# Network of gated, state-space, attention and feed-forward blocks ending in mixture-of-experts

A Trainium2 kernel in Tile, and a series of changes to it. Each change is traced through the code, then its result is given.

The kernel runs 256 tokens through mixing, attention, state-space and dense feed-forward parts, then through `Moe`, which has eight experts of `NFB` = 7 blocks each. `load_w` brings weights into `raw` tiles and splits them into `wh` and `wl` halves, and the tensor engine accumulates three products per tile in PSUM. In `Moe`, `unit` transposes activations into `z` and prefetches some weights, `gather` builds `xgh` and `xgl` for two experts at a time, `down` works one block behind `hidden`, and `finish` adds each expert's result into `acc`, which is the tile `z`. `late_slots` runs under `If(r > 128)`, after which `stats` and `apply` normalise `acc` and store it. Dependencies tracked per tile order the engines, and pools such as `big` (9 slots), `wp` (4 per tag) and `nab` (2) bound how many tiles are live.

## The kernel

This version passes the check below. Parts that the changes do not touch are left out, as marked.

~~~python
import math
from contextlib import ExitStack
import numpy as np
import concourse.bass as bass
import concourse.tile as tile
from concourse import mybir
from concourse._compat import with_exitstack
from concourse.bass import ds
F32 = mybir.dt.float32
F32R = mybir.dt.float32r
BF = mybir.dt.bfloat16
I32 = mybir.dt.int32
AF = mybir.ActivationFunctionType
OP = mybir.AluOpType
AX = mybir.AxisListType
PSUM = bass.MemoryType.PSUM
DRAM = bass.MemoryType.DRAM
T = 256
NEG = -1e30
ALPHA = 4.0 ** 0.25
NFB = 7
VEC = ["mix_norm_g", "xattn_norm_g", "mem_norm_g", "ffn_norm_g", "final_norm_g",
# ... lines 23 to 25 left out
VCOL = {n: 8 * i for i, n in enumerate(VEC)}
@with_exitstack
def tile_net(ctx: ExitStack, tc: tile.TileContext, A):
    nc = tc.nc
    V, S, G, TE = nc.vector, nc.scalar, nc.gpsimd, nc.tensor
    tt, stt, tsc = V.tensor_tensor, V.scalar_tensor_tensor, V.tensor_scalar
    act = S.activation
    const = ctx.enter_context(tc.tile_pool(name="const", bufs=1))
    rawp = ctx.enter_context(tc.tile_pool(name="raw", bufs=4))
    wp = ctx.enter_context(tc.tile_pool(name="wp", bufs=4))
    big = ctx.enter_context(tc.tile_pool(name="big", bufs=9))
    sm = ctx.enter_context(tc.tile_pool(name="sm", bufs=2))
    ps_mm = ctx.enter_context(tc.tile_pool(name="ps_mm", bufs=4, space=PSUM))
    ps_sc = ctx.enter_context(tc.tile_pool(name="ps_sc", bufs=2, space=PSUM))
    ps_tr = ctx.enter_context(tc.tile_pool(name="ps_tr", bufs=2, space=PSUM))
    dram = ctx.enter_context(tc.tile_pool(name="dram", bufs=1, space=DRAM))
    def bigt(name, shape=(128, 8, 256), dt=F32):
        return big.tile(list(shape), dt, tag="big", name=name)
    vec = const.tile([128, 8 * len(VEC)], F32, name="vec")
    G.dma_start(vec, A["vec"])
    def col(name, k):
        return vec[:, VCOL[name] + k:VCOL[name] + k + 1]
    jp = const.tile([128, 128], I32, name="jp")
    G.iota(jp, pattern=[[1, 128]], base=0, channel_multiplier=-1)
    ident = const.tile([128, 128], F32, name="ident")
    tsc(ident, jp, 0.0, None, op0=OP.is_equal)
    ones = const.tile([128, 128], F32, name="ones")
    V.memset(ones, 1.0)
    nmean = const.tile([128, 128], F32, name="nmean")
    V.memset(nmean, -1.0 / 1024.0)
    def split(h, l, src, scale=None):
        if scale is None:
            act(h, src, AF.Copy)
            tt(l, src, h.bitcast(F32), op=OP.subtract)
        else:
            act(h, src, AF.Copy, scale=scale)
            stt(l, src, scale, h.bitcast(F32), op0=OP.mult, op1=OP.subtract)
    def load_w(ap, kt, cw, pool_cols=0, raw=None):
        n = kt * cw // 2
        if raw is None:
            raw = rawp.tile([128, 2048], F32, tag="raw", name="raw")
            nc.sync.dma_start(raw[:, :2 * n], ap)
        out = []
        for i in range(2):
            h = wp.tile([128, 1024], F32R, tag="wh", name="wh")
            l = wp.tile([128, 1024], F32R, tag="wl", name="wl")
            r = raw[:, i * n:(i + 1) * n]
            act(h[:, :n], r, AF.Copy)
            m = n - pool_cols
            tt(l[:, :m], r[:, :m], h[:, :m].bitcast(F32), op=OP.subtract)
            if pool_cols:
                G.tensor_tensor(out=l[:, m:n], in0=r[:, m:], in1=h[:, m:n].bitcast(F32), op=OP.subtract)
            out.append(tuple(t[:, :n].rearrange("p (k c) -> p k c", c=cw) for t in (h, l)))
        return out
    def cm_unit(w, x, kt, k0=0, out=None, start=True, stop=True):
        xh, xl = x
        no = w[0][0].shape[2] // 128
        if out is None:
            out = [ps_mm.tile([128, 2, 256], F32, tag="mm", name="mm") for _ in range((no + 1) // 2)]
# ... lines 85 to 94 left out
    def tm_unit(w, x, kt):
        xh, xl = x
        out = ps_mm.tile([128, 2, 256], F32, tag="mm", name="mm")
# ... lines 98 to 107 left out
    def rsqrt(v, n):
        h = sm.tile([128, 16], F32, tag="rq", name="rq", bufs=6)[:, :n]
        y = sm.tile([128, 16], F32, tag="rq", name="rq", bufs=6)[:, :n]
        a = sm.tile([128, 16], F32, tag="rq", name="rq", bufs=6)[:, :n]
# ... lines 112 to 119 left out
    def tok_sums(acc):
        p = ps_tr.tile([128, 512], F32, tag="tr", name="tsum")
        for t in range(2):
            TE.matmul(p[:, t:t + 1], acc[:, t * 128:(t + 1) * 128], ones[:, 0:1], start=t == 0,
                      stop=True, skip_group_check=True)
        return p
    def bcast_tok(r):
        d = sm.tile([128, 2, 128], F32, tag="diag", name="diag", bufs=1)
        p = ps_tr.tile([128, 512], F32, tag="tr", name="bc")
        for t in range(2):
            tsc(d[:, t], ident, r[:, t:t + 1], None, op0=OP.mult)
            TE.matmul(p[:, t * 128:(t + 1) * 128], ones, d[:, t], start=t == 0, stop=True,
                      skip_group_check=True)
        return p[:, :256]
    def rs_of(acc, eps):
        p = tok_sums(acc)
        v = sm.tile([128, 2], F32, tag="var", name="var")
        tsc(v, p[:, 0:2], 1.0 / 1024.0, eps, op0=OP.mult, op1=OP.add)
        return rsqrt(v, 2)
    def over2(ap):
        return ap[:, None, :].to_broadcast([128, 2, 256])
    def square_acc(acc, chunk, c, eng=V):
        sq = sm.tile([128, 2, 256], F32, tag="t2", name="sq", bufs=6)
        act(sq, chunk, AF.Square)
        if c == 0:
            eng.tensor_tensor(out=acc, in0=sq[:, 0], in1=sq[:, 1], op=OP.add)
        else:
            for j in range(2):
                eng.tensor_tensor(out=acc, in0=acc, in1=sq[:, j], op=OP.add)
    def acc_tile():
        return sm.tile([128, 256], F32, tag="acc", name="acc", bufs=3)
    def rms_full(src, gname):
# ... lines 152 to 156 left out
        for c in range(4):
            n = sm.tile([128, 2, 256], F32, tag="t2", name="nrm", bufs=6)
# ... lines 159 to 163 left out
    class Residual:
        def __init__(self, h, gname):
            self.h, self.g = h, gname
            self.acc = acc_tile()
            self.xh, self.xl = bigt("xh", dt=F32R), bigt("xl", dt=F32R)
        def unit(self, c, p):
            ch = self.h[:, 2 * c:2 * c + 2]
            tt(ch, ch, p, op=OP.add)
            for k in (2 * c, 2 * c + 1):
                split(self.xh[:, k], self.xl[:, k], self.h[:, k], col(self.g, k))
            square_acc(self.acc, ch, c, G)
        def finish(self):
            self.rs = rs_of(self.acc, 1e-6)
            pb = bcast_tok(self.rs)
            self.rsB = sm.tile([128, 256], F32, tag="rsB", name="rsB", bufs=1)
            act(self.rsB, pb, AF.Copy)
    class Norm:
        def __init__(self, z, g, b):
            self.z, self.g, self.b = z, g, b
            self.acc = acc_tile()
            self.eh, self.el = bigt("eh", (128, 8, 258), F32R), bigt("el", (128, 8, 258), F32R)
            for i, n in enumerate((g, b)):
                v = vec[:, VCOL[n]:VCOL[n] + 8]
                act(self.eh[:, :, 256 + i], v, AF.Copy)
                tt(self.el[:, :, 256 + i], v, self.eh[:, :, 256 + i].bitcast(F32), op=OP.subtract)
        def unit(self, c):
            z = self.z
            for k in (2 * c, 2 * c + 1):
                split(self.eh[:, k, :256], self.el[:, k, :256], z[:, k], col(self.g, k))
            if c == 0:
                tt(self.acc, z[:, 0], z[:, 1], op=OP.add)
            else:
                for k in (2 * c, 2 * c + 1):
                    tt(self.acc, self.acc, z[:, k], op=OP.add)
        def center(self, pre=None):
            z, self.pre = self.z, pre
            pm = ps_tr.tile([128, 512], F32, tag="tr", name="mean")[:, :256]
            TE.matmul(pm, nmean, self.acc, start=True, stop=True)
            self.nmu = const2.tile([128, 256], F32, tag="nmu", name="nmu", bufs=1)
# ... lines 203 to 209 left out
        def finish(self, eps=1e-5):
            z, p, pre = self.z, self.sums, self.pre
            v = sm.tile([128, 2], F32, tag="var", name="var")
            if pre is None:
                tsc(v, p[:, 0:2], 1.0 / 1024.0, eps, op0=OP.mult, op1=OP.add)
                rs = rsqrt(v, 2)
            else:
                r2 = sm.tile([128, 2], F32, tag="r2", name="r2")
                tt(r2, pre, pre, op=OP.mult)
                stt(v, p[:, 0:2], 1.0 / 1024.0, r2, op0=OP.mult, op1=OP.mult)
                tsc(v, v, eps, None, op0=OP.add)
                rs = rsqrt(v, 2)
                tt(rs, rs, pre, op=OP.mult)
            pb = bcast_tok(rs)
            self.rsB = sm.tile([128, 256], F32, tag="rsB", name="rsB", bufs=1)
            act(self.rsB, pb, AF.Copy)
            self.xh, self.xl = bigt("xh", dt=F32R), bigt("xl", dt=F32R)
            for k in range(8):
                b = col(self.b, k)
                stt(z[:, k], z[:, k], col(self.g, k), pb, op0=OP.mult, op1=OP.mult)
                act(self.xh[:, k], z[:, k], AF.Identity, bias=b)
                stt(self.xl[:, k], z[:, k], b, self.xh[:, k].bitcast(F32), op0=OP.add, op1=OP.subtract)
                G.tensor_scalar(z[:, k], z[:, k], b, None, op0=OP.add)
            return self.xh, self.xl
        def early(self, w, dst):
            out = [ps_mm.tile([128, 512], F32, tag="mm", name="mm") for _ in range(2)]
# ... lines 236 to 241 left out
            c = const2.tile([128, 2, 2], F32, tag="wgb", name="wgb", bufs=8)
# ... lines 243 to 246 left out
        def settle(self, dst, c):
            for o in range(2):
                stt(dst[:, o], self.nmu, c[:, o, 0:1], dst[:, o], op0=OP.mult, op1=OP.add)
            tt(dst, dst, over2(self.rsB), op=OP.mult)
    def transpose4(srcs):
        p = ps_tr.tile([128, 4, 128], F32, tag="tr", name="tp")
        for i, s in enumerate(srcs):
            TE.transpose(p[:, i, :], s, ident)
        return p
# ... lines 256 to 269 left out
    zs = sm.tile([128, 2, 4], F32, tag="zs", name="zs", bufs=1)
# ... lines 271 to 283 left out
    mu = sm.tile([128, 2], F32, tag="mu", name="mu")
    V.tensor_reduce(out=mu, in_=zs, op=OP.add, axis=AX.X)
    tsc(mu, mu, 1.0 / 1024.0, None, op0=OP.mult)
    ss = sm.tile([128, 2], F32, tag="var", name="ss")
    ss2 = sm.tile([128, 2, 2], F32, tag="var4", name="ss2")
    for t in range(2):
        tsc(zv[:, t], zv[:, t], mu[:, t:t + 1], None, op0=OP.subtract)
        for q in range(2):
            junk = sm.tile([128, 512], F32, tag="t2", name="junk", bufs=6)
# ... lines 293 to 300 left out
    for c in range(4):
        p = cm_unit(load_w(w_in[2 + c], 8, 256), n, 8)[0]
        act(zu[:, 2 * c:2 * c + 2], p, AF.Gelu_apprx_tanh)
        step()
    def gate(i, nm):
        dst = bigt(nm)
        for c in range(4):
            p = cm_unit(load_w(w_in[10 + 4 * i + c], 8, 256), n, 8)[0]
            act(dst[:, 2 * c:2 * c + 2], p, AF.Tanh, scale=0.5)
            step()
        return dst
    yh, yl = bigt("yh", dt=F32R), bigt("yl", dt=F32R)
    for t in range(2):
        for q in range(2):
            p = ps_sc.tile([128, 4, 128], F32, tag="sc", name="sgu")
# ... lines 316 to 319 left out
            y = sm.tile([128, 4, 128], F32, tag="t2", name="sguy", bufs=6)
# ... lines 321 to 352 left out
    for i in range(2):
        a = sm.tile([128, 2, 256], F32, tag="t2", name="glu", bufs=6)
# ... lines 355 to 364 left out
    for u in range(2):
        ps = cm_unit(load_w(A["w_proj_a"][u], 4, 512), (ah, al), 4)
        for i in range(2):
            c = 2 * u + i
            y = sm.tile([128, 2, 256], F32, tag="t2", name="pa", bufs=6)
# ... lines 370 to 382 left out
    for t in range(2):
        for q in range(2):
            p = ps_sc.tile([128, 2, 256], F32, tag="sc", name="xs")
# ... lines 386 to 390 left out
            mx = sm.tile([128, 2], F32, tag="mx", name="mx")
            den = sm.tile([128, 2], F32, tag="den", name="den")
            V.tensor_reduce(out=mx, in_=p, op=OP.max, axis=AX.X)
            tsc(mx, mx, -1.0 / 16.0, None, op0=OP.mult)
            e = sm.tile([128, 2, 256], F32, tag="t2", name="xe", bufs=6)
# ... lines 396 to 405 left out
    for hd in range(4):
        p = ps_sc.tile([128, 2, 256], F32, tag="sc", name="xo")
# ... lines 408 to 417 left out
    const2 = ctx.enter_context(tc.tile_pool(name="const2", bufs=1))
    cosT = const2.tile([128, 256], F32, name="cosT")
    sinT = const2.tile([128, 256], F32, name="sinT")
    perm = const2.tile([128, 128], F32, name="perm")
    swm = const2.tile([128, 2, 256], F32, name="swm")
    nam = const2.tile([128, 64], F32, name="nam")
    sink = const2.tile([128, 2, 8], F32, name="sink")
# ... lines 425 to 427 left out
    hb = const2.tile([128, 2, 16], F32, name="hb")
    tsc(hb.rearrange("p a b -> p (a b)"), vec[:, VCOL["b_gate_2.0a"]:VCOL["b_gate_2.0a"] + 32], 0.5, None,
        op0=OP.mult)
    def dense_ffn(wg, wu, wd1, wd2, x, rsB, finish, nrm=None):
# ... lines 432 to 442 left out
        for c in range(11):
# ... lines 444 to 447 left out
            g = sm.tile([128, 2, 256], F32, tag="t2", name="fg", bufs=6)
            u = sm.tile([128, 2, 256], F32, tag="t2", name="fu", bufs=6)
# ... lines 450 to 476 left out
    def ffn1_fin(c, p):
        if c == 0:
            norms.append(Norm(h, "emb_ln_g_2", "emb_ln_b_2"))
        ch = h[:, 2 * c:2 * c + 2]
        tt(ch, ch, p, op=OP.add)
        square_acc(acc_sq, ch, c, G)
        for k in (2 * c, 2 * c + 1):
            act(h[:, k], h[:, k], AF.Copy, scale=col("final_norm_g", k))
        norms[0].unit(c)
    dense_ffn(A["w_gate"], A["w_up"], A["w_down1"], A["w_down2"], (res.xh, res.xl), res.rsB, ffn1_fin)
    nabp = ctx.enter_context(tc.tile_pool(name="nabp", bufs=2))
    def attention(qT, kT, ktile, v_of, bias, sink_of, yh, yl):
        po = [ps_sc.tile([128, 8, 64], F32, tag="sc", name="po") for _ in range(2)]
        den = sm.tile([128, 2, 8], F32, tag="aden", name="aden")
        def values(i, s, e):
            o = 2 * i + s
            tp = transpose4([e[:, t, m * 128:(m + 1) * 128] for t in range(2) for m in range(2)])
            pT = sm.tile([128, 4, 128], F32, tag="t2", name="pT", bufs=6)
            act(pT, tp, AF.Copy)
            for t in range(2):
                for m in range(2):
                    TE.matmul(po[t][:, o], pT[:, 2 * t + m], v_of(m, i, s), start=m == 0, stop=m == 1)
        last = None
        for i in range(4):
            for s in range(2):
                r, o = slice(s * 64, (s + 1) * 64), 2 * i + s
                p = ps_mm.tile([128, 2, 256], F32, tag="mm", name="as")
# ... lines 504 to 506 left out
                e = sm.tile([128, 2, 256], F32, tag="t2", name="ae", bufs=6)
                stt(e, p, 0.125, bias(i, s), op0=OP.mult, op1=OP.add)
                mx = sm.tile([128, 2], F32, tag="mx", name="mx")
# ... lines 510 to 512 left out
                else:
                    sk = sink_of(i, s)
                    tsc(mx, mx, sk, -1.0, op0=OP.max, op1=OP.mult)
                    es = sm.tile([128, 2], F32, tag="es", name="es")
# ... lines 517 to 527 left out
        for t in range(2):
            tk = slice(t * 128, (t + 1) * 128)
            o = sm.tile([128, 8, 64], F32, tag="t2", name="ao", bufs=6)
# ... lines 531 to 535 left out
    def nab(l):
        out = [nabp.tile([128, 4, 2, 256], F32, tag="nab", name="nab") for _ in range(2)]
        for i, bt in enumerate(out):
            G.dma_start(bt, A["rpb"][l, i])
            bf = bt.rearrange("p h t (r c) -> p (h t r) c", c=64)
            G.tensor_tensor(out=bf, in0=bf, in1=nam[:, None, :].to_broadcast([128, 32, 64]), op=OP.add)
        return out
    def mixer(l, x, nrm, bias, done):
# ... lines 544 to 547 left out
        kv, qr = (sm.tile([128, 2, 256], F32, tag="t2", name=n, bufs=6) for n in ("kv", "qr"))
# ... lines 549 to 565 left out
        def rope(dst, src, n):
            p = ps_tr.tile([128, 2, 256], F32, tag="tr", name="rp")
            for j in range(n):
                TE.matmul(p[:, j], perm, src[:, j], start=j == 0, stop=True, skip_group_check=True)
            a = sm.tile([128, 2, 256], F32, tag="t2", name="ra", bufs=6)
            b = lambda t: t[:, None, :].to_broadcast([128, n, 256])
            tt(a[:, :n], p[:, :n], b(sinT), op=OP.mult)
            G.tensor_tensor(out=dst, in0=src, in1=b(cosT), op=OP.mult)
            tt(dst, dst, a[:, :n], op=OP.add)
# ... lines 575 to 582 left out
        qr = sm.tile([128, 2, 256], F32, tag="t2", name="qr", bufs=6)
# ... lines 584 to 589 left out
        def both():
            yield from att
            yield from attention(qs, ks, lambda i: 0, lambda m, i, s: vs[:, m, s * 64:(s + 1) * 64],
                                 lambda i, s: swm, lambda i, s: sink[:, l, i + 4 * s:i + 4 * s + 1], sh, sl)
# ... lines 594 to 613 left out
        for u in range(2):
            ps = cm_unit(load_w(A["w_branch_sw_2"][l, u], 4, 512), (sh, sl), 4)
            for i in range(2):
                c = 2 * u + i
                y = sm.tile([128, 2, 256], F32, tag="t2", name="my", bufs=6)
# ... lines 619 to 630 left out
    def ln1_unit(c):
        if c == 0:
            ln.append(Norm(x, "ln1_g_2.0", "ln1_b_2.0"))
        ln[0].unit(c)
# ... lines 635 to 637 left out
    def ffn2_fin(c, p):
        if c == 0:
            ln.append(Norm(x, "ln2_g_2.0", "ln2_b_2.0"))
        ch = x[:, 2 * c:2 * c + 2]
        stt(ch, ch, ALPHA, p, op0=OP.mult, op1=OP.add)
        ln[1].unit(c)
# ... lines 644 to 650 left out
class S5:
    NG = 4
    def __init__(self, tc, A, dram, env):
        self.tc, self.nc, self.A = tc, tc.nc, A
        self.__dict__.update(env)
        self.st = ExitStack()
        self.p = self.st.enter_context(tc.tile_pool(name="s5", bufs=1))
        self.ud = dram.tile([4, 128, 256], F32, name="s5u")
        self.kd = dram.tile([32, 16, 240], F32, name="s5k")
        self.yd = dram.tile([32, 16, 8, 32], F32, name="s5y")
        self.u = self.p.tile([128, 4, 8, 32], F32, tag="s5A", name="s5_u")
    def close(self):
        self.st.close()
    def take(self, c, p):
        nc = self.nc
        for q in range(2):
            nc.scalar.activation(self.u[:, 2 * c + q], p[:, q].rearrange("p (k j) -> p j k", j=8), AF.Copy)
        nc.gpsimd.dma_start(self.ud[2 * c:2 * c + 2].rearrange("q p x -> p q x"),
                            self.u[:, 2 * c:2 * c + 2].rearrange("p q j k -> p q (j k)"))
    def exp(self, dst, x):
        V = self.nc.vector
# ... lines 672 to 687 left out
    def sincos(self, s, c, w):
        V = self.nc.vector
# ... lines 690 to 730 left out
    def t64(self, dt=F32):
        return self.p.tile([128, 64], dt, tag="s5t", name="s5t", bufs=11)
    def cmul(self, ore, oim, are, aim, bre, bim, shape):
        V = self.nc.vector
        n = int(np.prod(shape[1:]))
        t = [self.p.tile([128, 512], F32, tag="s5_tmp", name="s5cm", bufs=2) for _ in range(2)]
# ... lines 737 to 744 left out
    def prep(self):
        nc, V, G, p, A = self.nc, self.nc.vector, self.nc.gpsimd, self.p, self.A
        t = lambda nm: p.tile([128, 64], F32, name=nm)
# ... lines 748 to 750 left out
        self.Dd = p.tile([16, 32, 16], F32, name="s5_Dd")
# ... lines 752 to 759 left out
        NP = 9
        Pr = p.tile([128, NP, 64], F32, tag="s5_QQ", name="s5_pr", bufs=2)
        Pi = p.tile([128, NP, 64], F32, tag="s5_PP", name="s5_pi")
# ... lines 763 to 783 left out
        self.sgn = p.tile([128, 1], F32, name="s5_sgn")
# ... lines 785 to 790 left out
        self.Lq = [p.tile([128, 64, 9], F32, name=f"s5_lq{i}") for i in range(2)]
# ... lines 792 to 799 left out
        E = [Eb[:, i] for i in range(2)]
        q = [p.tile([128, 1, 32], F32, name=f"s5_q{i}") for i in range(4)]
        self.r8 = p.tile([128, 32], F32, name="s5_r8")
# ... lines 803 to 828 left out
    def load_u(self):
        self.UY = self.bigt("s5_UY", (128, 2, 32, 32))
        uv = self.ud.rearrange("q (a c) (j k) -> j c (q a) k", c=16, j=8)
        for j in range(8):
            self.nc.scalar.dma_start(self.UY[j * 16:(j + 1) * 16, 0], uv[j])
    def weights(self, b):
        nc, p, V, G, NG = self.nc, self.p, self.nc.vector, self.nc.gpsimd, self.NG
        gs = slice(b * NG, (b + 1) * NG)
        ld = p.tile([128, 2, NG, 4, 16], F32, name="s5_bc")
# ... lines 838 to 842 left out
        E1, E2, En, x0 = (p.tile(shape, F32, name=f"s5_E{i}") for i in range(4))
# ... lines 844 to 851 left out
        QQ = p.tile([128, 2, NG, 9, 16], F32, tag="s5_QQ", name="s5_QQ", bufs=2)
        PP = p.tile([128, 2, NG, 8, 16], F32, tag="s5_PP", name="s5_PP")
        for dst, Z1, Z2, n in ((PP, E1, E2, 8), (QQ, C1, C2, 9)):
            e1 = V if n == 8 else G
            for d in range(2):
# ... lines 857 to 860 left out
                tmp = p.tile([128, NG, 9, 16], F32, tag="s5_tmp", name="s5_tmp", bufs=2)[:, :, :n]
# ... lines 862 to 865 left out
    def kernel_rows(self, b, QQ, En):
        nc, p, V, S, TE, NG = self.nc, self.p, self.nc.vector, self.nc.scalar, self.nc.tensor, self.NG
        gs = slice(b * NG, (b + 1) * NG)
        kf = self.ps_sc.tile([16, NG, 8, 16], F32, tag="sc", name="kf")
        kb = self.ps_sc.tile([16, NG, 8, 16], F32, tag="sc", name="kb")
# ... lines 871 to 875 left out
        Kc = p.tile([16, NG, 15, 16], F32, name="s5_Kc")
# ... lines 877 to 881 left out
    def chunk_sums(self, b, PP):
        p, S, TE, NG = self.p, self.nc.scalar, self.nc.tensor, self.NG
        PT = p.tile([128, NG, 2, 2, 64], F32, tag="s5_PT", name="s5_PT")
        for gg in range(0, NG, 2):
            pt = self.ps_tr.tile([128, 2, 2, 128], F32, tag="tr", name="s5pt")
# ... lines 887 to 891 left out
        X = self.ps_tr.tile([128, 2, NG, 32], F32, tag="tr", name="s5X")
# ... lines 893 to 897 left out
    def scan(self, b, X):
# ... lines 899 to 902 left out
        z = [p.tile(shape, F32, tag=f"s5_z{i}", name=f"s5_z{i}") for i in range(2)]
        y = [p.tile(shape, F32, name=f"s5_y{i}") for i in range(2)]
        mul = lambda o, a, c, e=V: e.tensor_tensor(out=o, in0=a, in1=c, op=OP.mult)
        R = p.tile(shape, F32, name="s5_R")
# ... lines 907 to 921 left out
        SS = p.tile([128, 2, NG, 32], F32, name="s5_SS")
        v = [p.tile(shape, F32, tag=f"s5_{"zzvv"[i]}{i}", name=f"s5_v{i}") for i in range(4)]
# ... lines 924 to 938 left out
    def from_states(self, b, QQ, SS):
        S, TE, NG = self.nc.scalar, self.nc.tensor, self.NG
        yq = self.ps_tr.tile([128, NG, 32], F32, tag="tr", name="s5yq")
        fl = lambda x: x.rearrange("p a b -> p (a b)")
        for g in range(NG):
            TE.matmul(yq[:, g], fl(QQ[:, 0, g, 1:9]), SS[:, 0, g], start=g == 0, stop=False, skip_group_check=True)
            TE.matmul(yq[:, g], fl(QQ[:, 1, g, 0:8]), SS[:, 1, g], start=False, stop=True, skip_group_check=True)
        S.activation(self.UY[:, 1, b * NG:(b + 1) * NG], yq, AF.Copy)
    def steps(self):
        nb = 32 // self.NG
        W = {0: self.weights(0)}
        yield
        for b in range(nb):
            QQ, PP, En = W.pop(b)
            X = self.chunk_sums(b, PP)
            if b + 1 < nb:
# ... lines 955 to 957 left out
            SS = self.scan(b, X)
            yield
            self.from_states(b, QQ, SS)
            yield
        nc, p, V, S, TE = self.nc, self.p, self.nc.vector, self.nc.scalar, self.nc.tensor
        yv = self.yd.rearrange("g c j k -> j c g k")
        gy = self.UY[:, 1]
        for hb in range(2):
            MT = [self.p.tile([128, 8, 128], F32, tag="s5A", name="s5_MT"),
                  self.p.tile([128, 8, 128], F32, tag="s5_PT", name="s5_MT")]
            for i in range(2):
                g0 = 16 * hb + 8 * i
                for j in range(8):
                    src = self.kd[g0:g0 + 8, :, (7 - j) * 16:(7 - j) * 16 + 128].rearrange("g c x -> c g x")
                    (S if j % 2 else nc.gpsimd).dma_start(MT[i][16 * j:16 * j + 16], src)
            ym = self.ps_tr.tile([128, 16, 32], F32, tag="tr", name="s5ym")
            for g in range(16):
# ... lines 975 to 980 left out
        for j in range(8):
            (S if j % 2 else nc.gpsimd).dma_start(yv[j], gy[16 * j:16 * j + 16])
        self.y = p.tile([128, 4, 256], F32, tag="s5_PP", name="s5_yout")
        nc.gpsimd.dma_start(self.y, self.yd.rearrange("(q a) c j k -> (a c) q (j k)", q=4))
class Moe:
    def __init__(self, tc, A, x, env, ctx):
        self.tc, self.nc, self.A, self.x = tc, tc.nc, A, x
        self.__dict__.update(env)
        self.mp = ctx.enter_context(tc.tile_pool(name="moe", bufs=1))
    def tile(self, shape, nm, dt=F32):
        return self.mp.tile(list(shape), dt, name=nm)
    def setup(self):
        nc, A, vec = self.nc, self.A, self.vec
        V, TE = nc.vector, nc.tensor
        rt = self.tile([128, 8, 8], "rt")
        nc.gpsimd.dma_start(rt, A["router"])
        self.bef = self.tile([128, 8, 8], "bef")
        nc.gpsimd.dma_start(self.bef, A["c_bef"])
        self.rgb = self.tile([128, 8, 2, 8], "rgb")
        for i, n in enumerate(("ln1_g_2.1", "ln1_b_2.1")):
            v = vec[:, VCOL[n]:VCOL[n] + 8, None].to_broadcast([128, 8, 8])
            V.tensor_tensor(out=self.rgb[:, :, i], in0=rt, in1=v, op=OP.mult)
        p = self.ps_tr.tile([128, 512], F32, tag="tr", name="rs")
        for k in range(8):
            TE.matmul(p[:, :16], self.ones, self.rgb[:, k].rearrange("p a b -> p (a b)"), start=k == 0, stop=k == 7)
        self.rsum = self.tile([128, 2, 8], "rsum")
        V.tensor_copy(self.rsum.rearrange("p a b -> p (a b)"), p[:, :16])
        self.gb = self.gain_shift(1)
    def gain_shift(self, l):
        t = self.nabp.tile([128, 2, 1024], F32, tag="nab", name="gb")
        for i, n in enumerate((f"ln{l}_g_2", f"ln{l}_b_2")):
            a = self.A[f"t_{n}"]
            self.nc.gpsimd.dma_start(t[:, i], bass.AP(tensor=a.tensor, offset=a.offset, ap=[[0, 128], [1, 1024]]))
        return t
    def unit(self, c):
        if c == 0:
            self.setup()
            self.z = self.bigt("z", (128, 2, 1024))
            self.zs = self.tile([128, 2, 4, 6], "zs")
            self.ahead = {}
            for i in range(7):
                nm, fb, u = ("moe_gate", "moe_up")[i // 2 % 2], i // 4, i % 2
                if i < 5:
                    raw = self.bigt("raw", (128, 2048))
                elif i == 5:
                    raw = self.mp.tile([128, 2048], F32, name="raw")
                else:
                    raw = self.nabp.tile([128, 2048], F32, tag="nab", name="raw")
                self.ahead[nm, 0, fb, u] = raw
                self.nc.sync.dma_start(raw, self.A[nm][0, fb, u])
            self.lg = self.ps_sc.tile([128, 512], F32, tag="sc", name="lg")
        for k in (2 * c, 2 * c + 1):
            for t in range(2):
                self.nc.tensor.matmul(self.lg[:, 8 * t:8 * t + 8], self.x[:, k, t * 128:(t + 1) * 128], self.rgb[:, k, 0],
                                      start=k == 0 and t == 0, stop=k == 7, skip_group_check=True)
        tp = self.transpose4([self.x[:, 2 * c + j, t * 128:(t + 1) * 128] for t in range(2) for j in range(2)])
        for t in range(2):
            p = tp[:, 2 * t:2 * t + 2].rearrange("p a b -> p (a b)")
            self.nc.vector.bn_stats(out=self.zs[:, t, c], in_=p)
            self.nc.scalar.activation(self.z[:, t, c * 256:(c + 1) * 256], p, AF.Copy)
    def stats(self, parts):
        V, sm = self.nc.vector, self.sm
        mv = sm.tile([128, 2, 2], F32, tag="mv", name="mv")
        for t in range(2):
            V.bn_aggr(out=mv[:, t], in_=parts[:, t])
        v = sm.tile([128, 2], F32, tag="var", name="var")
        V.tensor_scalar(v, mv[:, :, 1], 1e-5, None, op0=OP.add)
        rs = self.rsqrt(v, 2)
        nmu, nmr = (sm.tile([128, 2], F32, tag=n, name=n) for n in ("mu", "nmr"))
        V.tensor_scalar(nmu, mv[:, :, 0], -1.0, None, op0=OP.mult)
        V.tensor_tensor(out=nmr, in0=nmu, in1=rs, op=OP.mult)
        return nmu, rs, nmr
    def route(self, nmu, rs):
        nc = self.nc
        V, S, TE, m = nc.vector, nc.scalar, nc.tensor, self.tile
        tt, stt, tsc, act = V.tensor_tensor, V.scalar_tensor_tensor, V.tensor_scalar, S.activation
        p = self.lg
        L = m([128, 2, 8], "L")
        for t in range(2):
            stt(L[:, t], self.rsum[:, 0], nmu[:, t:t + 1], p[:, 8 * t:8 * t + 8], op0=OP.mult, op1=OP.add)
            stt(L[:, t], L[:, t], rs[:, t:t + 1], self.rsum[:, 1], op0=OP.mult, op1=OP.add)
        rank, cmp = m([128, 2, 8], "rank"), m([128, 2, 8, 2, 8], "cmp")
        for t in range(2):
            a = L[:, t, None, :].to_broadcast([128, 8, 8])
            b = L[:, t, :, None].to_broadcast([128, 8, 8])
            tt(cmp[:, t, :, 0], a, b, op=OP.is_gt)
            tt(cmp[:, t, :, 1], a, b, op=OP.is_equal)
# ... lines 1068 to 1072 left out
        p = self.ps_tr.tile([128, 512], F32, tag="tr", name="ps")
# ... lines 1074 to 1077 left out
        pc = self.ps_tr.tile([128, 512], F32, tag="tr", name="pc")
# ... lines 1079 to 1091 left out
        for t in range(2):
            act(wt[:, t], L[:, t], AF.Exp, bias=mx[:, t:t + 1])
        tt(wt, wt, sel, op=OP.mult)
        V.tensor_reduce(out=mx, in_=wt, op=OP.add, axis=AX.X)
        V.reciprocal(out=mx, in_=mx)
        tt(wt, wt, mx[:, :, None].to_broadcast([128, 2, 8]), op=OP.mult)
        self.pos, self.wt = pos, wt
    def apply(self, z, nmr, rs, gb, sink):
        V, S, G = self.nc.vector, self.nc.scalar, self.nc.gpsimd
        for q in range(2):
            for t in range(2):
                cs = slice(q * 512, (q + 1) * 512)
                zz = z[:, t, cs]
                S.activation(zz, zz, AF.Identity, scale=rs[:, t:t + 1], bias=nmr[:, t:t + 1])
                V.tensor_tensor(out=zz, in0=zz, in1=gb[:, 0, cs], op=OP.mult)
                V.tensor_tensor(out=zz, in0=zz, in1=gb[:, 1, cs], op=OP.add)
                sink(t, cs, zz)
    def gather(self, e, pool, tag):
        nc, sm, pos = self.nc, self.sm, self.pos
        V, TE, act = nc.vector, nc.tensor, nc.scalar.activation
        oh = sm.tile([128, 2, 256], F32R, tag="t2", name="oh", bufs=6)
        for t in range(2):
            for s in range(2):
                V.tensor_scalar(oh[:, t, s * 128:(s + 1) * 128], self.io, pos[:, t, e + s:e + s + 1], None,
                                op0=OP.is_equal)
        gh, gl = self.bigt("xgh", dt=F32R), self.bigt("xgl", dt=F32R)
        gain, shift = ((lambda k, n=n: self.vec[:, VCOL[n] + k:VCOL[n] + k + 1]) for n in ("ln1_g_2.1", "ln1_b_2.1"))
        for k in range(8):
            p = pool.tile([128, 512], F32, tag=tag, name="gp")[:, :256]
            for i, src in enumerate((self.xth, self.xtl)):
                for t in range(2):
                    TE.matmul(p, src[:, t, k * 128:(k + 1) * 128], oh[:, t], start=i == 0 and t == 0,
                              stop=i == 1 and t == 1)
            v = sm.tile([128, 256], F32, tag="t2", name="gv", bufs=6)
            act(gh[:, k], p, AF.Identity, scale=gain(k), bias=shift(k))
            if k % 2:
                act(v, p, AF.Identity, scale=gain(k), bias=shift(k))
            else:
                V.tensor_scalar(v, p, gain(k), shift(k), op0=OP.mult, op1=OP.add)
            V.tensor_tensor(out=gl[:, k], in0=v, in1=gh[:, k].bitcast(F32), op=OP.subtract)
        out = []
        for s in range(2):
            c = slice(s * 128, (s + 1) * 128)
            pt = self.transpose4([oh[:, t, c].bitcast(F32) for t in range(2)])
            ot = self.mp.tile([128, 256], F32R, tag="oht", name="oht", bufs=4)
            act(ot, pt[:, 0:2].rearrange("p a b -> p (a b)"), AF.Copy)
            pw = self.ps_tr.tile([128, 512], F32, tag="tr", name="pw")
            for t in range(2):
                TE.matmul(pw[:, 0:1], oh[:, t, c].bitcast(F32), self.wt[:, t, e + s:e + s + 1], start=t == 0,
                          stop=t == 1)
            ws = sm.tile([128, 1], F32, tag="ws", name="ws", bufs=4)
            V.tensor_copy(ws, pw[:, 0:1])
            out.append((gh[:, :, c], gl[:, :, c], ot, ws))
        return out
    PC = 256
    def down(self, y, hT, e, fb):
        TE = self.nc.tensor
        hh, hl = hT
        for u in range(2):
            w = self.load_w(self.A["moe_down"][e, fb, u], 2, 1024, self.PC)
            for k in range(2):
                wh, wl = w[k]
                f = 2 * u + k
                for o in range(2):
                    cs = slice(o * 512, (o + 1) * 512)
                    for i, (a, b) in enumerate(((hh, wh), (hl, wh), (hh, wl))):
                        TE.matmul(y[o], a[:, f, :], b[:, 0, cs], start=fb == 0 and f == 0 and i == 0,
                                  stop=fb == NFB - 1 and f == 3 and i == 2)
    def finish(self, xg, y):
        TE = self.nc.tensor
        gh, gl, ot, ws = xg
        yh = self.mp.tile([128, 1024], F32R, tag="t4", name="yh", bufs=2)
        yl = self.mp.tile([128, 1024], F32R, tag="t4", name="yl", bufs=2)
        for o in range(2):
            cs = slice(o * 512, (o + 1) * 512)
            self.split(yh[:, cs], yl[:, cs], y[o], ws)
            for t in range(2):
                tk = slice(t * 128, (t + 1) * 128)
                p = self.ps_tr.tile([128, 512], F32, tag="tr", name="sp")
                TE.matmul(p, ot[:, tk], yh[:, cs], start=True, stop=False)
                TE.matmul(p, ot[:, tk], yl[:, cs], start=False, stop=True)
                self.nc.vector.tensor_tensor(out=self.acc[:, t, cs], in0=self.acc[:, t, cs], in1=p, op=OP.add)
    def hidden(self, xg, e, fb):
        TE, sm, act, V = self.nc.tensor, self.sm, self.nc.scalar.activation, self.nc.vector
        gh, gl, ot, ws = xg
        ps = []
        for nm in ("moe_gate", "moe_up"):
            p = self.ps_mm.tile([128, 512], F32, tag="mm", name="gu")
            for u in range(2):
                w = self.load_w(self.A[nm][e, fb, u], 4, 512, self.PC, self.ahead.pop((nm, e, fb, u), None))
                for k in range(4):
                    wh, wl = w[k // 2]
                    for j, (a, b) in enumerate(((gh, wh), (gl, wh), (gh, wl))):
                        TE.matmul(p, a[:, 4 * u + k], b[:, k % 2], start=u == 0 and k == 0 and j == 0,
                                  stop=u == 1 and k == 3 and j == 2)
            ps.append(p)
        v = sm.tile([128, 512], F32, tag="t2", name="mv", bufs=6)
        act(v, ps[0], AF.Silu)
        V.tensor_tensor(out=v, in0=v, in1=ps[1], op=OP.mult)
        tp = self.transpose4([v[:, q * 128:(q + 1) * 128] for q in range(4)])
        hh = sm.tile([128, 4, 128], F32R, tag="t2", name="mhh", bufs=6)
        hl = sm.tile([128, 4, 128], F32R, tag="t2", name="mhl", bufs=6)
        self.split(hh, hl, tp)
        return hh, hl
    def run(self):
        nc, A, z, sm, m = self.nc, self.A, self.z, self.sm, self.tile
        V, S, act = nc.vector, nc.scalar, nc.scalar.activation
        self.tri, self.ones_b = m([128, 128], "tri", BF), m([128, 128], "ones_b", BF)
        V.memset(self.ones_b, 1.0)
        V.tensor_scalar(self.tri, self.jp, 0.0, None, op0=OP.is_gt)
        self.io = m([128, 128], "io")
        nc.gpsimd.iota(self.io, pattern=[[1, 128]], base=0, channel_multiplier=0,
                       allow_small_or_imprecise_dtypes=True)
        nmu, rs, nmr = self.stats(self.zs)
        self.xth, self.xtl = self.bigt("xth", (128, 2, 1024), F32R), self.bigt("xtl", (128, 2, 1024), F32R)
        self.route(nmu, rs)
        for q in range(2):
            for t in range(2):
                cs = slice(q * 512, (q + 1) * 512)
                zz = z[:, t, cs]
                V.tensor_scalar(zz, zz, rs[:, t:t + 1], nmr[:, t:t + 1], op0=OP.mult, op1=OP.add)
                self.split(self.xth[:, t, cs], self.xtl[:, t, cs], zz)
        self.acc = acc = z
        g, b = self.gb[:, 0], self.gb[:, 1]
        for q in range(4):
            cs = slice(q * 256, (q + 1) * 256)
            for t in range(2):
                nc.gpsimd.tensor_tensor(out=z[:, t, cs], in0=z[:, t, cs], in1=g[:, cs], op=OP.mult)
                nc.gpsimd.tensor_tensor(out=z[:, t, cs], in0=z[:, t, cs], in1=b[:, cs], op=OP.add)
                nc.gpsimd.tensor_scalar(acc[:, t, cs], z[:, t, cs], ALPHA, None, op0=OP.mult)
        gb = self.gain_shift(2)
        xgs, ys, hT = {}, {}, {}
        blocks = [(e, fb) for e in range(8) for fb in range(NFB)]
        for i in range(len(blocks) + 1):
            if i < len(blocks):
                e, fb = blocks[i]
                if i == 0 or (e % 2 == 1 and fb == 3 and e < 7):
                    e0 = 0 if i == 0 else e + 1
                    xgs[e0], xgs[e0 + 1] = self.gather(e0, *((self.ps_mm, "mm") if i == 0 else (self.ps_tr, "tr")))
                hT[i] = self.hidden(xgs[e], e, fb)
            if i > 0:
                e, fb = blocks[i - 1]
                if fb == 0:
                    ys[e] = [self.ps_sc.tile([128, 512], F32, tag="sc", name="yd") for _ in range(2)]
                self.down(ys[e], hT.pop(i - 1), e, fb)
                if fb == NFB - 1:
                    self.finish(xgs.pop(e), ys.pop(e))
        r = nc.values_load(self.ci[0:1, 0:1], min_val=0, max_val=T)
        with self.tc.If(r > 128):
            with self.tc.For_i(0, 8, 1) as e:
                late_slots(e, nc, A, self.bigt, sm, self.mp, self.rawp, self.ps_mm, self.ps_sc, self.ps_tr,
                           self.transpose4, self.io, self.pos, self.wt, self.xth, self.xtl, acc, self.vec)
        parts = m([128, 2, 2, 6], "parts")
        for t in range(2):
            for q in range(2):
                V.bn_stats(out=parts[:, t, q], in_=acc[:, t, q * 512:(q + 1) * 512])
        nmu, rs, nmr = self.stats(parts)
        self.apply(acc, nmr, rs, gb,
                   lambda t, cs, zz: nc.sync.dma_start(A["out"][t * 128:(t + 1) * 128, cs], zz))
def late_slots(e, nc, A, bigt, sm, mp, rawp, ps_mm, ps_sc, ps_tr, transpose4, io, pos, wt, xth, xtl, acc, vec):
    V, S, TE = nc.vector, nc.scalar, nc.tensor
    tt, act = V.tensor_tensor, S.activation
    pe = sm.tile([128, 2, 2], F32, tag="rq", name="pe", bufs=6)
# ... lines 1255 to 1257 left out
    oh = sm.tile([128, 2, 128], F32, tag="t2", name="loh", bufs=6)
# ... lines 1259 to 1261 left out
    for k in range(8):
        p = ps_tr.tile([128, 512], F32, tag="tr", name="lgp")[:, :128]
        n = 0
        for src in (xth, xtl):
            for t in range(2):
                TE.matmul(p, src[:, t, k * 128:(k + 1) * 128].bitcast(F32), oh[:, t], start=n == 0, stop=n == 3)
                n += 1
        act(g[:, k], p, AF.Identity, scale=vec[:, VCOL["ln1_g_2.1"] + k:VCOL["ln1_g_2.1"] + k + 1],
            bias=vec[:, VCOL["ln1_b_2.1"] + k:VCOL["ln1_b_2.1"] + k + 1])
    pt = transpose4([oh[:, t] for t in range(2)])
    ot = mp.tile([128, 256], F32, tag="oht", name="lot", bufs=4)
    act(ot, pt[:, 0:2].rearrange("p a b -> p (a b)"), AF.Copy)
    pw = ps_tr.tile([128, 512], F32, tag="tr", name="lpw")
    for t in range(2):
        TE.matmul(pw[:, 0:1], oh[:, t], pe[:, 1, t:t + 1], start=t == 0, stop=t == 1)
    ws = sm.tile([128, 1], F32, tag="ws", name="lws", bufs=4)
    V.tensor_copy(ws, pw[:, 0:1])
    def load(nm, fb, u, kt):
        raw = rawp.tile([128, 2048], F32, tag="raw", name="raw")
        nc.sync.dma_start(raw, A[nm][ds(e, 1), fb, u].rearrange("a p k c -> p (a k c)"))
        return raw.rearrange("p (k c) -> p k c", k=kt)
    y = [ps_sc.tile([128, 512], F32, tag="sc", name="lyd") for _ in range(2)]
    for fb in range(NFB):
        ps = []
        for nm in ("moe_gate", "moe_up"):
            p = ps_mm.tile([128, 512], F32, tag="mm", name="lgu")
            for u in range(2):
                w = load(nm, fb, u, 4)
                for k in range(4):
                    TE.matmul(p, g[:, 4 * u + k], w[:, k], start=u == 0 and k == 0, stop=u == 1 and k == 3)
            ps.append(p)
        v = sm.tile([128, 512], F32, tag="t2", name="lmv", bufs=6)
# ... lines 1294 to 1296 left out
        hT = sm.tile([128, 4, 128], F32, tag="t2", name="lmh", bufs=6)
        act(hT, tp, AF.Copy)
        for u in range(2):
            w = load("moe_down", fb, u, 2)
            for k in range(2):
                for o in range(2):
                    TE.matmul(y[o], hT[:, 2 * u + k], w[:, k, o * 512:(o + 1) * 512],
                              start=fb == 0 and u == 0 and k == 0, stop=fb == NFB - 1 and u == 1 and k == 1)
    ys = mp.tile([128, 1024], F32, tag="t4", name="lyh", bufs=2)
    for o in range(2):
        act(ys[:, o * 512:(o + 1) * 512], y[o], AF.Copy, scale=ws)
    for t in range(2):
        for o in range(2):
            cs = slice(o * 512, (o + 1) * 512)
            p = ps_tr.tile([128, 512], F32, tag="tr", name="lsp")
            TE.matmul(p, ot[:, t * 128:(t + 1) * 128], ys[:, cs], start=True, stop=True)
            tt(acc[:, t, cs], acc[:, t, cs], p, op=OP.add)
def units(w, kt, cw):
    K, N = w.shape
    return np.ascontiguousarray(
        w.reshape(K // (128 * kt), kt, 128, N // cw, cw).transpose(3, 0, 2, 1, 4))
def layout(i):
# ... lines 1319 to 1389 left out
    d["c_nam"] = np.tile(np.where(ok, 0.0, NEG).astype(f), (2, 1))
    d["c_bef"] = np.broadcast_to(np.tril(np.ones((8, 8), f), -1)[None], (128, 8, 8))
    return {k: np.ascontiguousarray(v, dtype=f) for k, v in d.items()}
def kernel(**inputs):
# ... lines 1394 to 1398 left out
    for k, v in arrays.items():
        feed[f"in_{k}"] = v
        A[k] = nc.dram_tensor(f"in_{k}", v.shape, mybir.dt.from_np(v.dtype), kind="ExternalInput").ap()
    A["out"] = nc.dram_tensor("out_0_dram", (T, 1024), F32, kind="ExternalOutput").ap()
# ... lines 1403 to 1408 left out
~~~

## The check

Each version is built for the chip and then run in the instruction-level simulator with its race detector on. The run must end, and the outputs must be finite and agree with the reference within bounds. A version can fail by a data race (a PSUM bank conflict among them), a semaphore race, a deadlock, NaN or inf, wrong values, a read of memory that it has not written, or a refusal by the build. The simulator fills memory that was never written with NaN and refuses most reads of bytes that still belong to an earlier tile. Tile gives a tile its slot at its first write; tiles of one tag take their slots in the order in which the code first writes them, while other ready work may be reordered; a deadlock over slots is found when the kernel is built.

## Change 1, to the kernel above

~~~diff
--- before.py
+++ after.py
@@ -1006,6 +1006,7 @@
         self.rsum = self.tile([128, 2, 8], "rsum")
         V.tensor_copy(self.rsum.rearrange("p a b -> p (a b)"), p[:, :16])
         self.gb = self.gain_shift(1)
+        nc.gpsimd.tensor_scalar(self.gb, self.gb, ALPHA, None, op0=OP.mult)
     def gain_shift(self, l):
         t = self.nabp.tile([128, 2, 1024], F32, tag="nab", name="gb")
         for i, n in enumerate((f"ln{l}_g_2", f"ln{l}_b_2")):
@@ -1018,14 +1019,15 @@
             self.z = self.bigt("z", (128, 2, 1024))
             self.zs = self.tile([128, 2, 4, 6], "zs")
             self.ahead = {}
-            for i in range(7):
-                nm, fb, u = ("moe_gate", "moe_up")[i // 2 % 2], i // 4, i % 2
-                if i < 5:
+            for i, key in enumerate([("moe_gate", 1, 0), ("moe_gate", 1, 1), ("moe_up", 1, 0), ("moe_up", 1, 1),
+                                     ("moe_down", 0, 0), ("moe_down", 0, 1)]):
+                if i < 4:
                     raw = self.bigt("raw", (128, 2048))
-                elif i == 5:
+                elif i == 4:
                     raw = self.mp.tile([128, 2048], F32, name="raw")
                 else:
                     raw = self.nabp.tile([128, 2048], F32, tag="nab", name="raw")
+                nm, fb, u = key
                 self.ahead[nm, 0, fb, u] = raw
                 self.nc.sync.dma_start(raw, self.A[nm][0, fb, u])
             self.lg = self.ps_sc.tile([128, 512], F32, tag="sc", name="lg")
@@ -1148,7 +1150,7 @@
         TE = self.nc.tensor
         hh, hl = hT
         for u in range(2):
-            w = self.load_w(self.A["moe_down"][e, fb, u], 2, 1024, self.PC)
+            w = self.load_w(self.A["moe_down"][e, fb, u], 2, 1024, self.PC, self.ahead.pop(("moe_down", e, fb, u), None))
             for k in range(2):
                 wh, wl = w[k]
                 f = 2 * u + k
@@ -1208,18 +1210,11 @@
         for q in range(2):
             for t in range(2):
                 cs = slice(q * 512, (q + 1) * 512)
-                zz = z[:, t, cs]
-                V.tensor_scalar(zz, zz, rs[:, t:t + 1], nmr[:, t:t + 1], op0=OP.mult, op1=OP.add)
-                self.split(self.xth[:, t, cs], self.xtl[:, t, cs], zz)
+                zz, h = z[:, t, cs], self.xth[:, t, cs]
+                act(zz, zz, AF.Identity, scale=rs[:, t:t + 1], bias=nmr[:, t:t + 1])
+                act(h, zz, AF.Copy)
+                nc.gpsimd.tensor_tensor(out=self.xtl[:, t, cs], in0=zz, in1=h.bitcast(F32), op=OP.subtract)
         self.acc = acc = z
-        g, b = self.gb[:, 0], self.gb[:, 1]
-        for q in range(4):
-            cs = slice(q * 256, (q + 1) * 256)
-            for t in range(2):
-                nc.gpsimd.tensor_tensor(out=z[:, t, cs], in0=z[:, t, cs], in1=g[:, cs], op=OP.mult)
-                nc.gpsimd.tensor_tensor(out=z[:, t, cs], in0=z[:, t, cs], in1=b[:, cs], op=OP.add)
-                nc.gpsimd.tensor_scalar(acc[:, t, cs], z[:, t, cs], ALPHA, None, op0=OP.mult)
-        gb = self.gain_shift(2)
         xgs, ys, hT = {}, {}, {}
         blocks = [(e, fb) for e in range(8) for fb in range(NFB)]
         for i in range(len(blocks) + 1):
@@ -1229,6 +1224,11 @@
                     e0 = 0 if i == 0 else e + 1
                     xgs[e0], xgs[e0 + 1] = self.gather(e0, *((self.ps_mm, "mm") if i == 0 else (self.ps_tr, "tr")))
                 hT[i] = self.hidden(xgs[e], e, fb)
+                if i == 2:
+                    for j in range(2):
+                        b = self.gb[:, j, None, :].to_broadcast([128, 2, 1024])
+                        nc.gpsimd.tensor_tensor(out=acc, in0=acc, in1=b, op=(OP.mult, OP.add)[j])
+                    gb = self.gain_shift(2)
             if i > 0:
                 e, fb = blocks[i - 1]
                 if fb == 0:
~~~

The change prescales `self.gb` by `ALPHA`, moves the gain and shift of `acc` into the block loop at `i == 2`, prefetches block-1 gate/up and block-0 down weights, and moves normalisation work to other engines. Two things are to be checked: whether the `big` slots suffice until the prefetched `raw` tiles are consumed, and whether `acc` holds the scaled, shifted value before `finish` first adds to it.

`big` has `bufs=9`. `unit` now puts four `raw` tiles there, and the two `moe_down` tiles go to the `moe` pool and to tag `nab`. With `z`, `xth`, `xtl`, `xgh` and `xgl` that is 4 + 5 = 9, so the first `gather` can complete before any `raw` in `big` is released. Block 0 finds no gate or up key and loads through the four slots of `rawp`. Its matmuls then free `wh` and `wl`, and `hidden` of block 1 pops the four tiles. In `nab`, `self.gb` and `("moe_down", 0, 1)` fill both slots, and their last reads, at `i == 2` and `i == 1`, precede the tile of `gain_shift(2)`.

The new `tensor_scalar` makes `self.gb` hold ALPHA·g and ALPHA·b. `act` writes normalised rows into `z`, and the instructions that fill `xth` and `xtl` read them earlier in the code than the update at `i == 2`. At `i == 2` the multiply and add give z·ALPHA·g + ALPHA·b, which equals ALPHA·(z·g + b). `acc` is `z`, so its accesses are ordered as written, and `finish` first runs at `i == 7`. `apply` uses the unscaled `gb` bound at `i == 2`.

Verdict: it passes the check.

Result: the version passed the check.

## Change 2, to the kernel above

This one passes the check and is taken as given; a later change starts from it.

~~~diff
--- before.py
+++ after.py
@@ -1148,7 +1148,7 @@
         TE = self.nc.tensor
         hh, hl = hT
         for u in range(2):
-            w = self.load_w(self.A["moe_down"][e, fb, u], 2, 1024, self.PC)
+            w = self.load_w(self.A["moe_down"][e, fb, u], 2, 1024, self.PC, self.ahead.pop(("moe_down", e, fb, u), None))
             for k in range(2):
                 wh, wl = w[k]
                 f = 2 * u + k
@@ -1157,7 +1157,7 @@
                     for i, (a, b) in enumerate(((hh, wh), (hl, wh), (hh, wl))):
                         TE.matmul(y[o], a[:, f, :], b[:, 0, cs], start=fb == 0 and f == 0 and i == 0,
                                   stop=fb == NFB - 1 and f == 3 and i == 2)
-    def finish(self, xg, y):
+    def finish(self, xg, y, parts=None):
         TE = self.nc.tensor
         gh, gl, ot, ws = xg
         yh = self.mp.tile([128, 1024], F32R, tag="t4", name="yh", bufs=2)
~~~

## Change 3, on top of change 2

~~~diff
--- before.py
+++ after.py
@@ -1018,14 +1018,15 @@
             self.z = self.bigt("z", (128, 2, 1024))
             self.zs = self.tile([128, 2, 4, 6], "zs")
             self.ahead = {}
-            for i in range(7):
-                nm, fb, u = ("moe_gate", "moe_up")[i // 2 % 2], i // 4, i % 2
+            for i, key in enumerate([("moe_gate", 1, 0), ("moe_gate", 1, 1), ("moe_up", 1, 0), ("moe_up", 1, 1),
+                                     ("moe_down", 0, 0), ("moe_down", 0, 1), ("moe_gate", 2, 0)]):
                 if i < 5:
                     raw = self.bigt("raw", (128, 2048))
                 elif i == 5:
                     raw = self.mp.tile([128, 2048], F32, name="raw")
                 else:
                     raw = self.nabp.tile([128, 2048], F32, tag="nab", name="raw")
+                nm, fb, u = key
                 self.ahead[nm, 0, fb, u] = raw
                 self.nc.sync.dma_start(raw, self.A[nm][0, fb, u])
             self.lg = self.ps_sc.tile([128, 512], F32, tag="sc", name="lg")
@@ -1157,7 +1158,7 @@
                     for i, (a, b) in enumerate(((hh, wh), (hl, wh), (hh, wl))):
                         TE.matmul(y[o], a[:, f, :], b[:, 0, cs], start=fb == 0 and f == 0 and i == 0,
                                   stop=fb == NFB - 1 and f == 3 and i == 2)
-    def finish(self, xg, y, parts=None):
+    def finish(self, xg, y):
         TE = self.nc.tensor
         gh, gl, ot, ws = xg
         yh = self.mp.tile([128, 1024], F32R, tag="t4", name="yh", bufs=2)
~~~

The change makes the seven prefetched tiles hold block-1 gate/up, block-0 down and one block-2 gate unit, and drops the unused `parts` argument of `finish`. Two things are to be checked: whether the nine `big` slots can hold the five `raw` tiles until their readers run alongside `z`, `xth`, `xtl`, `xgh` and `xgl`, and whether each `self.ahead` key is popped by the load needing that data.

`big` has nine slots. Five hold `raw` tiles: gate and up of block 1, and `("moe_down", 0, 0)`. `z`, `xth`, `xtl` and `xgh` take the other four, so `xgl` is the tenth tile. `z` lives on as `acc`, `xth` and `xtl` serve later gathers, and `xgh` is read by the same matmul groups as `xgl`. Only a `raw` can make room.

Block 0 has no gate or up key and loads through `rawp`. Each `load_w` writes two `wh` tiles, so the two gate loads fill all four `wh` slots. The pair `(gl, wh)` must read each of them, and `gl` is `xgl`. The fifth `wh`, for `moe_up` of block 0, waits for one to be released. The `wh` tiles that would consume a `raw` from `big` belong to block 1 and to `down`, later in the same tag. So `xgl` waits for a `raw`, the `raw` for a `wh` slot, and the `wh` slot for a matmul that needs `xgl`.

The seven keys do match the later pops, but the build finds this closed circle first.

Verdict: it deadlocks.

Result: the version deadlocked.

~~~text
DeadlockException: Deadlock detected!
Tile wh_13560 (needed by I-13562, InstActivation from kernel.py::73) is waiting for a slot of tag 'wh' (without tag= or offset=, a tile's tag is its name) of pool 'wp' (bufs=4); all of that tag's slots are held by wh_13511, wh_13516, wh_13535, wh_13540.
Tile raw_13838 (needed by I-13839, InstDMACopy from kernel.py::67) is waiting for a slot of tag 'raw' (without tag= or offset=, a tile's tag is its name) of pool 'raw' (bufs=4); all of that tag's slots are held by raw_13558, raw_13582, raw_13789, raw_13814.
Tile xgl_13415 (needed by I-13424, InstTensorTensor from kernel.py::1132) is waiting for a slot of tag 'big' of pool 'big' (bufs=9); all of that tag's slots are held by raw_13049, raw_13051, raw_13053, raw_13055, raw_13057, xgh_13414, xth_13326, xtl_13327, z_13047.
[cut]
~~~

## Change 4, on top of change 1

~~~diff
--- before.py
+++ after.py
@@ -1105,8 +1105,9 @@
                 cs = slice(q * 512, (q + 1) * 512)
                 zz = z[:, t, cs]
                 S.activation(zz, zz, AF.Identity, scale=rs[:, t:t + 1], bias=nmr[:, t:t + 1])
-                V.tensor_tensor(out=zz, in0=zz, in1=gb[:, 0, cs], op=OP.mult)
-                V.tensor_tensor(out=zz, in0=zz, in1=gb[:, 1, cs], op=OP.add)
+                eng = G if (q, t) == (1, 0) else V
+                eng.tensor_tensor(out=zz, in0=zz, in1=gb[:, 0, cs], op=OP.mult)
+                eng.tensor_tensor(out=zz, in0=zz, in1=gb[:, 1, cs], op=OP.add)
                 sink(t, cs, zz)
     def gather(self, e, pool, tag):
         nc, sm, pos = self.nc, self.sm, self.pos
@@ -1159,7 +1160,7 @@
                     for i, (a, b) in enumerate(((hh, wh), (hl, wh), (hh, wl))):
                         TE.matmul(y[o], a[:, f, :], b[:, 0, cs], start=fb == 0 and f == 0 and i == 0,
                                   stop=fb == NFB - 1 and f == 3 and i == 2)
-    def finish(self, xg, y):
+    def finish(self, xg, y, parts=None):
         TE = self.nc.tensor
         gh, gl, ot, ws = xg
         yh = self.mp.tile([128, 1024], F32R, tag="t4", name="yh", bufs=2)
@@ -1173,6 +1174,8 @@
                 TE.matmul(p, ot[:, tk], yh[:, cs], start=True, stop=False)
                 TE.matmul(p, ot[:, tk], yl[:, cs], start=False, stop=True)
                 self.nc.vector.tensor_tensor(out=self.acc[:, t, cs], in0=self.acc[:, t, cs], in1=p, op=OP.add)
+                if parts is not None:
+                    self.nc.vector.bn_stats(out=parts[:, t, o], in_=self.acc[:, t, cs])
     def hidden(self, xg, e, fb):
         TE, sm, act, V = self.nc.tensor, self.sm, self.nc.scalar.activation, self.nc.vector
         gh, gl, ot, ws = xg
@@ -1213,8 +1216,10 @@
                 zz, h = z[:, t, cs], self.xth[:, t, cs]
                 act(zz, zz, AF.Identity, scale=rs[:, t:t + 1], bias=nmr[:, t:t + 1])
                 act(h, zz, AF.Copy)
-                nc.gpsimd.tensor_tensor(out=self.xtl[:, t, cs], in0=zz, in1=h.bitcast(F32), op=OP.subtract)
+                (nc.gpsimd if q == 1 and t == 0 else V).tensor_tensor(out=self.xtl[:, t, cs], in0=zz, in1=h.bitcast(F32),
+                                                                      op=OP.subtract)
         self.acc = acc = z
+        parts = m([128, 2, 2, 6], "parts")
         xgs, ys, hT = {}, {}, {}
         blocks = [(e, fb) for e in range(8) for fb in range(NFB)]
         for i in range(len(blocks) + 1):
@@ -1225,9 +1230,11 @@
                     xgs[e0], xgs[e0 + 1] = self.gather(e0, *((self.ps_mm, "mm") if i == 0 else (self.ps_tr, "tr")))
                 hT[i] = self.hidden(xgs[e], e, fb)
                 if i == 2:
-                    for j in range(2):
-                        b = self.gb[:, j, None, :].to_broadcast([128, 2, 1024])
-                        nc.gpsimd.tensor_tensor(out=acc, in0=acc, in1=b, op=(OP.mult, OP.add)[j])
+                    for q in range(8):
+                        cs = slice((q // 2) * 256, (q // 2 + 1) * 256)
+                        for j in range(2):
+                            nc.gpsimd.tensor_tensor(out=acc[:, q % 2, cs], in0=acc[:, q % 2, cs], in1=self.gb[:, j, cs],
+                                                    op=(OP.mult, OP.add)[j])
                     gb = self.gain_shift(2)
             if i > 0:
                 e, fb = blocks[i - 1]
@@ -1235,16 +1242,15 @@
                     ys[e] = [self.ps_sc.tile([128, 512], F32, tag="sc", name="yd") for _ in range(2)]
                 self.down(ys[e], hT.pop(i - 1), e, fb)
                 if fb == NFB - 1:
-                    self.finish(xgs.pop(e), ys.pop(e))
+                    self.finish(xgs.pop(e), ys.pop(e), parts if e == 7 else None)
         r = nc.values_load(self.ci[0:1, 0:1], min_val=0, max_val=T)
         with self.tc.If(r > 128):
             with self.tc.For_i(0, 8, 1) as e:
                 late_slots(e, nc, A, self.bigt, sm, self.mp, self.rawp, self.ps_mm, self.ps_sc, self.ps_tr,
                            self.transpose4, self.io, self.pos, self.wt, self.xth, self.xtl, acc, self.vec)
-        parts = m([128, 2, 2, 6], "parts")
-        for t in range(2):
-            for q in range(2):
-                V.bn_stats(out=parts[:, t, q], in_=acc[:, t, q * 512:(q + 1) * 512])
+            for t in range(2):
+                for q in range(2):
+                    V.bn_stats(out=parts[:, t, q], in_=acc[:, t, q * 512:(q + 1) * 512])
         nmu, rs, nmr = self.stats(parts)
         self.apply(acc, nmr, rs, gb,
                    lambda t, cs, zz: nc.sync.dma_start(A["out"][t * 128:(t + 1) * 128, cs], zz))
~~~

The change redistributes elementwise work between the vector and gpsimd engines, slices the `i == 2` update of `acc`, and computes `parts` in the last `finish`, with recomputation inside the `If`. Two things are to be checked: whether `parts` describes the final `acc` whichever way `r > 128` goes, and whether the sliced updates cover every element of `acc` exactly once before `finish` first adds to it.

`finish` for `e == 7` is the last `finish`, at `i == 56`. For each of its four pairs of `o` and `t` it adds `p` into `acc[:, t, cs]` and then writes `parts[:, t, o]` from that same 512-column slice. No later line of the block loop writes `acc`, so these four entries describe its final value when `r` is at most 128. When `r` exceeds 128, `late_slots` adds to `acc` in eight trips of `For_i`. The `bn_stats` loop stands inside the `If` but outside the `For_i`, so it rewrites all four entries afterwards. `stats(parts)` therefore reads written, current data on both ways.

At `i == 2`, `q // 2` runs over four slices of 256 columns and `q % 2` over the two token halves. The 8 pairs cover 2 × 1024 columns once each, with one multiply by `self.gb[:, 0]` and then one add of `self.gb[:, 1]`. Both halves of `self.gb` were scaled by `ALPHA` in `setup`. These accesses to `acc` precede `finish` at `i == 7` in the code, and the dependencies on that tile keep this order.

Verdict: it passes the check.

Result: the version passed the check.

## Change 5, to the kernel above

~~~diff
--- before.py
+++ after.py
@@ -1229,6 +1229,13 @@
                     e0 = 0 if i == 0 else e + 1
                     xgs[e0], xgs[e0 + 1] = self.gather(e0, *((self.ps_mm, "mm") if i == 0 else (self.ps_tr, "tr")))
                 hT[i] = self.hidden(xgs[e], e, fb)
+                if i == 2:
+                    for q in range(8):
+                        cs = slice((q // 2) * 256, (q // 2 + 1) * 256)
+                        for j in range(2):
+                            nc.gpsimd.tensor_tensor(out=acc[:, q % 2, cs], in0=acc[:, q % 2, cs], in1=self.gb[:, j, cs],
+                                                    op=(OP.mult, OP.add)[j])
+                    gb = self.gain_shift(2)
             if i > 0:
                 e, fb = blocks[i - 1]
                 if fb == 0:
~~~

The change adds, at `i == 2` in the block loop, a sliced gpsimd multiply and add of `self.gb` into `acc`, followed by a call of `gain_shift(2)`. Two things are to be checked: whether the two `nab` slots can serve `self.gb`, the prefetched `raw` and every `gain_shift(2)` tile in order, and whether `acc` holds the layer-norm output times `ALPHA` when `finish` first adds to it.

In `Moe`, four `nab` tiles are first written in this order: `self.gb`, the `raw` of `("moe_up", 1, 0)`, the `gain_shift(2)` tile before the loop, and the one at `i == 2`. The first two fill `bufs=2`. `self.gb` is now read until `i == 2`, so the third tile takes the slot of `raw` once `load_w` in block 1 has read it, or that of `self.gb` if its last read is done first. That load needs neither later tile. The third tile has no reader, because `gb` is bound anew before `apply`, so its slot comes free after its own DMAs. No circle arises over the slots.

The loop over `q in range(4)` still stands before the block loop and leaves `acc` = ALPHA·(z·g + b). The new lines read the same unscaled `self.gb`, so at `i == 2` `acc` becomes ALPHA·g²·z + ALPHA·g·b + b. `finish` first adds to it at `i == 7`, so every expert sum lands on this wrong residual. The final normalisation removes only a mean and a scale per token, while g and b are indexed by column. The error therefore reaches the output as wrong values.

Verdict: it gives wrong values.

Result: the version gave wrong values.

~~~text
output 0 (1, 256, 1024): relative error 2.494e-02 (under 2e-2 is asked for); farthest at (0, 42, 705): -3.1003382205963135 for -3.313145875930786
~~~

## Change 6, to the kernel above

~~~diff
--- before.py
+++ after.py
@@ -1018,14 +1018,15 @@
             self.z = self.bigt("z", (128, 2, 1024))
             self.zs = self.tile([128, 2, 4, 6], "zs")
             self.ahead = {}
-            for i in range(7):
-                nm, fb, u = ("moe_gate", "moe_up")[i // 2 % 2], i // 4, i % 2
-                if i < 5:
+            for i, key in enumerate([("moe_gate", 1, 0), ("moe_gate", 1, 1), ("moe_up", 1, 0), ("moe_up", 1, 1),
+                                     ("moe_down", 0, 0), ("moe_down", 0, 1)]):
+                if i < 4:
                     raw = self.bigt("raw", (128, 2048))
-                elif i == 5:
+                elif i == 4:
                     raw = self.mp.tile([128, 2048], F32, name="raw")
                 else:
                     raw = self.nabp.tile([128, 2048], F32, tag="nab", name="raw")
+                nm, fb, u = key
                 self.ahead[nm, 0, fb, u] = raw
                 self.nc.sync.dma_start(raw, self.A[nm][0, fb, u])
             self.lg = self.ps_sc.tile([128, 512], F32, tag="sc", name="lg")
@@ -1103,8 +1104,9 @@
                 cs = slice(q * 512, (q + 1) * 512)
                 zz = z[:, t, cs]
                 S.activation(zz, zz, AF.Identity, scale=rs[:, t:t + 1], bias=nmr[:, t:t + 1])
-                V.tensor_tensor(out=zz, in0=zz, in1=gb[:, 0, cs], op=OP.mult)
-                V.tensor_tensor(out=zz, in0=zz, in1=gb[:, 1, cs], op=OP.add)
+                eng = G if (q, t) == (1, 0) else V
+                eng.tensor_tensor(out=zz, in0=zz, in1=gb[:, 0, cs], op=OP.mult)
+                eng.tensor_tensor(out=zz, in0=zz, in1=gb[:, 1, cs], op=OP.add)
                 sink(t, cs, zz)
     def gather(self, e, pool, tag):
         nc, sm, pos = self.nc, self.sm, self.pos
@@ -1148,7 +1150,7 @@
         TE = self.nc.tensor
         hh, hl = hT
         for u in range(2):
-            w = self.load_w(self.A["moe_down"][e, fb, u], 2, 1024, self.PC)
+            w = self.load_w(self.A["moe_down"][e, fb, u], 2, 1024, self.PC, self.ahead.pop(("moe_down", e, fb, u), None))
             for k in range(2):
                 wh, wl = w[k]
                 f = 2 * u + k
~~~

The change prefetches block-1 gate/up and block-0 down weights into six tiles, lets `down` take them from `self.ahead`, and moves one quarter of the gain and shift in `apply` to gpsimd. Two things are to be checked: whether the `big` slots suffice while the four `raw` tiles await their readers, and whether the gpsimd quarter of `zz` is complete before `sink` stores it.

After `unit`, the printed lines up to the first `gather` use these `big` tiles: `z`, four `raw`, `xth`, `xtl`, `xgh` and `xgl`. That is 1 + 4 + 2 + 2 = 9, and `big` has nine slots, so `xgl` needs no release of a `raw`. Block 0 has no gate or up key in `self.ahead`, so its four loads use the four `rawp` slots. Its matmuls read `gh` and `gl` and free the `wh` and `wl` slots. `hidden` of block 1 pops the four `raw` tiles, and `down` of block 0 pops the two `moe_down` tiles. In `nab`, `self.gb` is last read before the loop, which leaves its slot for `gain_shift(2)`.

In `apply`, the pair `(1, 0)` selects `zz` as `z[:, 0, 512:1024]`. The scalar engine writes it, `G` multiplies and adds in place, and `sink` reads it for the DMA to `A["out"]`. All four touch one tile, so the dependencies on it keep them in this order, and the store waits for the add. `G` is bound at the top of `apply`, and both operands of its operations lie in SBUF.

Verdict: it passes the check.

Result: the version passed the check.

## Change 7, on top of change 4

~~~diff
--- before.py
+++ after.py
@@ -1242,7 +1242,7 @@
                     ys[e] = [self.ps_sc.tile([128, 512], F32, tag="sc", name="yd") for _ in range(2)]
                 self.down(ys[e], hT.pop(i - 1), e, fb)
                 if fb == NFB - 1:
-                    self.finish(xgs.pop(e), ys.pop(e), parts if e == 7 else None)
+                    self.finish(xgs.pop(e), ys.pop(e))
         r = nc.values_load(self.ci[0:1, 0:1], min_val=0, max_val=T)
         with self.tc.If(r > 128):
             with self.tc.For_i(0, 8, 1) as e:
~~~

The change stops passing `parts` to the `finish` call of the last expert, leaving the `bn_stats` loop inside the `If` as it was. Two things are to be checked: whether the `bn_stats` inside the `If` read `acc` after the last `late_slots` update, and whether every element of `parts` that `stats` reads has been written whichever way `r > 128` goes.

Inside the `If`, `For_i` makes eight trips of `late_slots`, and each trip adds into `acc` for both `t` and both `o`. The `bn_stats` loop follows at the level of the `If` and reads the same tile, so the dependencies on `acc` put it after the last trip. When `r` exceeds 128, all four entries of `parts` are written from the final `acc`.

`finish` writes `parts` only under `if parts is not None`. The single call is now `self.finish(xgs.pop(e), ys.pop(e))`, so the argument is `None` for all eight experts and that `bn_stats` is never emitted. The only writes left are the four inside the `If`. Their presence in the code gives `parts` a slot in the `moe` pool, but with `r` at most 128 the run skips them.

`stats(parts)` stands outside the `If`, and its `bn_aggr` reads `parts[:, t]` on both ways. On the skipped way those bytes still belong to whatever used them earlier, and the check refuses the read. A chip would normalise with meaningless statistics.

Verdict: it reads memory that it has not written, or goes out of bounds.

Result: the version read memory that it had not written, or went out of bounds.

~~~text
RuntimeError: Attempt to read data for sbuf tensor parts_13381 (id: 1541) accessed memory that's potentially conflicting with
  - s5_bc_2583 (line 837, id: 379)
~~~
